# Ordering between the TensorE norm-sum matmuls and the ScalarE reads of the shared NORM bank in the stick-breaking loop

A Trainium2 kernel in raw Bass, reviewed for correctness before it was run.

## The reference

~~~python
import math
import jax, jax.numpy as jnp
from jax import lax
import numpy as np
D_MODEL = 1024
BATCH = 1
SEQ = 512
DEPTH = 2
BLOCK_Q = 128
EPS = 1e-6
SB_HEADS = 8
SB_HEAD_DIM = 64
MLA_HEADS = 8
MLA_Q_LORA = 256
MLA_KV_LORA = 128
MLA_NOPE = 64
MLA_ROPE = 32
MLA_V = 64
ROPE_THETA = 10000.0
DSA_HEADS = 8
DSA_HEAD_DIM = 64
IDX_HEADS = 8
IDX_DIM = 32
TOPK_MAX = 256
REL_BUCKETS = 32
REL_MAX_DIST = 128
N_BRANCH = 3
BRANCH_WIDTH = 512
IN_SIZES = (SB_HEADS * SB_HEAD_DIM, SB_HEADS * SB_HEAD_DIM, SB_HEADS * SB_HEAD_DIM,
            MLA_Q_LORA, MLA_KV_LORA, MLA_ROPE,
            DSA_HEADS * DSA_HEAD_DIM, DSA_HEAD_DIM, DSA_HEAD_DIM,
            IDX_HEADS * IDX_DIM, IDX_DIM, IDX_HEADS,
            BRANCH_WIDTH, BRANCH_WIDTH, BRANCH_WIDTH,
            N_BRANCH * D_MODEL)
D_IN = sum(IN_SIZES)
kernel_name = 'hybrid_sb_mla_dsa_gated_block'
def _split_points(sizes):
    pts, acc = [], 0
    for s in sizes[:-1]:
        acc += s
        pts.append(acc)
    return pts
def rms_norm(x, g):
    xf = x.astype(jnp.float32)
    y = xf * lax.rsqrt(jnp.mean(xf * xf, axis=-1, keepdims=True) + EPS)
    return (y * g.astype(jnp.float32)).astype(x.dtype)
def apply_rope(x, cos, sin):
    xf = x.astype(jnp.float32)
    x1, x2 = xf[..., : MLA_ROPE // 2], xf[..., MLA_ROPE // 2:]
    return jnp.concatenate([x1 * cos - x2 * sin, x2 * cos + x1 * sin], axis=-1).astype(x.dtype)
def t5_bucket(dist):
    n = jnp.maximum(dist, 0)
    exact = REL_BUCKETS // 2
    nf = jnp.maximum(n, 1).astype(jnp.float32)
    large = exact + (jnp.log(nf / exact) / math.log(REL_MAX_DIST / exact)
                     * (REL_BUCKETS - exact)).astype(jnp.int32)
    large = jnp.minimum(large, REL_BUCKETS - 1)
    return jnp.where(n < exact, n, large)
def stick_breaking_attention(q, k, v):
    B, S, H, dh = q.shape
    kf, vf = k.astype(jnp.float32), v.astype(jnp.float32)
    key_idx = jnp.arange(S)
    def block(n):
        start = n * BLOCK_Q
        qb = lax.dynamic_slice_in_dim(q, start, BLOCK_Q, axis=1).astype(jnp.float32)
        z = jnp.einsum('bqhd,bkhd->bhqk', qb, kf) * (dh ** -0.5)
        q_idx = start + jnp.arange(BLOCK_Q)
        mask = key_idx[None, :] < q_idx[:, None]
        log_1m = jnp.where(mask, jax.nn.log_sigmoid(-z), 0.0)
        csum = jnp.cumsum(log_1m, axis=-1)
        log_a = jax.nn.log_sigmoid(z) + csum[..., -1:] - csum
        a = jnp.where(mask, jnp.exp(log_a), 0.0)
        return jnp.einsum('bhqk,bkhd->bqhd', a, vf)
    out = lax.map(block, jnp.arange(S // BLOCK_Q))
    return out.transpose(1, 0, 2, 3, 4).reshape(B, S, H * dh).astype(q.dtype)
def causal_softmax_attention(q, k, v, scale):
    B, S, H, _ = q.shape
    dv = v.shape[-1]
    kf, vf = k.astype(jnp.float32), v.astype(jnp.float32)
    key_idx = jnp.arange(S)
    def block(n):
        start = n * BLOCK_Q
        qb = lax.dynamic_slice_in_dim(q, start, BLOCK_Q, axis=1).astype(jnp.float32)
        logits = jnp.einsum('bqhd,bkhd->bhqk', qb, kf) * scale
        q_idx = start + jnp.arange(BLOCK_Q)
        mask = key_idx[None, :] <= q_idx[:, None]
        p = jax.nn.softmax(jnp.where(mask, logits, -jnp.inf), axis=-1)
        return jnp.einsum('bhqk,bkhd->bqhd', p, vf)
    out = lax.map(block, jnp.arange(S // BLOCK_Q))
    return out.transpose(1, 0, 2, 3, 4).reshape(B, S, H * dv).astype(q.dtype)
_gather_rows = jax.vmap(lambda a, i: a[i])
def dsa_attention(q, k, v, ix_q, ix_k, ix_w, positions, rel_bias):
    B, S, H, dh = q.shape
    topk = min(TOPK_MAX, S // 4)
    ixk = ix_k.astype(jnp.float32)
    key_idx = jnp.arange(S)
    def block(n):
        start = n * BLOCK_Q
        q_idx = start + jnp.arange(BLOCK_Q)
        iq = lax.dynamic_slice_in_dim(ix_q, start, BLOCK_Q, axis=1).astype(jnp.float32)
        iw = lax.dynamic_slice_in_dim(ix_w, start, BLOCK_Q, axis=1).astype(jnp.float32)
        s_idx = jax.nn.relu(jnp.einsum('bqhd,bkd->bqhk', iq, ixk) * (IDX_DIM ** -0.5))
        score = jnp.einsum('bqh,bqhk->bqk', iw * (IDX_HEADS ** -0.5), s_idx)
        score = jnp.where(key_idx[None, None, :] <= q_idx[None, :, None], score, -jnp.inf)
        _, sel = lax.top_k(score, topk)
        valid = sel <= q_idx[None, :, None]
        kg = _gather_rows(k, sel).astype(jnp.float32)
        vg = _gather_rows(v, sel).astype(jnp.float32)
        qb = lax.dynamic_slice_in_dim(q, start, BLOCK_Q, axis=1).astype(jnp.float32)
        logits = jnp.einsum('bqhd,bqkd->bqhk', qb, kg) * (dh ** -0.5)
        pq = lax.dynamic_slice_in_dim(positions, start, BLOCK_Q, axis=1)
        pk = _gather_rows(positions, sel)
        bias = rel_bias.astype(jnp.float32)[t5_bucket(pq[:, :, None] - pk)]
        logits = logits + jnp.moveaxis(bias, -1, 2)
        p = jax.nn.softmax(jnp.where(valid[:, :, None, :], logits, -jnp.inf), axis=-1)
        return jnp.einsum('bqhk,bqkd->bqhd', p, vg)
    out = lax.map(block, jnp.arange(S // BLOCK_Q))
    return out.transpose(1, 0, 2, 3, 4).reshape(B, S, H * dh).astype(q.dtype)
def hybrid_layer(x, positions, cos, sin, norm_g, w_in, q_norm_g, kv_norm_g, w_uq, w_ukv,
                 mla_q_g, mla_k_g, dsa_q_g, dsa_k_g, rel_bias, gate_b, w_branch, w_out):
    B, S, D = x.shape
    h = rms_norm(x, norm_g)
    proj = h @ w_in
    (sa_q, sa_k, sa_v, c_q, c_kv, k_pe, ds_q, ds_k, ds_v, ix_q, ix_k, ix_w,
     z_a, z_b, z_c, g) = jnp.split(proj, _split_points(IN_SIZES), axis=-1)
    y_a = stick_breaking_attention(sa_q.reshape(B, S, SB_HEADS, SB_HEAD_DIM),
                                   sa_k.reshape(B, S, SB_HEADS, SB_HEAD_DIM),
                                   sa_v.reshape(B, S, SB_HEADS, SB_HEAD_DIM))
    q_b = (rms_norm(c_q, q_norm_g) @ w_uq).reshape(B, S, MLA_HEADS, MLA_NOPE + MLA_ROPE)
    kv_b = (rms_norm(c_kv, kv_norm_g) @ w_ukv).reshape(B, S, MLA_HEADS, MLA_NOPE + MLA_V)
    k_nope, v_b = kv_b[..., :MLA_NOPE], kv_b[..., MLA_NOPE:]
    k_b = jnp.concatenate([k_nope, jnp.broadcast_to(k_pe[:, :, None, :], (B, S, MLA_HEADS, MLA_ROPE))], axis=-1)
    q_b = rms_norm(q_b, mla_q_g)
    k_b = rms_norm(k_b, mla_k_g)
    c4, s4 = cos[:, :, None, :], sin[:, :, None, :]
    q_b = jnp.concatenate([q_b[..., :MLA_NOPE], apply_rope(q_b[..., MLA_NOPE:], c4, s4)], axis=-1)
    k_b = jnp.concatenate([k_b[..., :MLA_NOPE], apply_rope(k_b[..., MLA_NOPE:], c4, s4)], axis=-1)
    y_b = causal_softmax_attention(q_b, k_b, v_b, (MLA_NOPE + MLA_ROPE) ** -0.5)
    y_c = dsa_attention(rms_norm(ds_q.reshape(B, S, DSA_HEADS, DSA_HEAD_DIM), dsa_q_g),
                        rms_norm(ds_k, dsa_k_g), ds_v,
                        ix_q.reshape(B, S, IDX_HEADS, IDX_DIM), ix_k, ix_w,
                        positions, rel_bias)
    branches = jnp.stack([y_a * jax.nn.silu(z_a), y_b * jax.nn.silu(z_b), y_c * jax.nn.silu(z_c)], axis=2)
    up = jnp.einsum('bsnc,ncd->bsnd', branches, w_branch)
    gates = jax.nn.sigmoid(g.reshape(B, S, N_BRANCH, D) + gate_b)
    merged = jnp.sum(gates * up, axis=2)
    return x + merged @ w_out
def setup_inputs(seed: int = 0) -> dict:
    key = jax.random.key(seed)
    ks = jax.random.split(key, 17)
    f32 = jnp.float32
    def nrm(k, shape, scale):
        return jax.random.normal(k, shape, f32) * scale
    def gain(k, shape):
        return 1.0 + 0.02 * jax.random.normal(k, shape, f32)
    x = jax.random.normal(ks[0], (BATCH, SEQ, D_MODEL), f32)
    offset = jax.random.randint(ks[1], (BATCH, 1), 0, 1024, dtype=jnp.int32)
    positions = offset + jnp.arange(SEQ, dtype=jnp.int32)[None, :]
    return {
        'x': x,
        'positions': positions,
        'norm_g': gain(ks[2], (DEPTH, D_MODEL)),
        'w_in': nrm(ks[3], (DEPTH, D_MODEL, D_IN), D_MODEL ** -0.5),
        'mla_q_norm_g': gain(ks[4], (DEPTH, MLA_Q_LORA)),
        'mla_kv_norm_g': gain(ks[5], (DEPTH, MLA_KV_LORA)),
        'mla_w_uq': nrm(ks[6], (DEPTH, MLA_Q_LORA, MLA_HEADS * (MLA_NOPE + MLA_ROPE)), MLA_Q_LORA ** -0.5),
        'mla_w_ukv': nrm(ks[7], (DEPTH, MLA_KV_LORA, MLA_HEADS * (MLA_NOPE + MLA_V)), MLA_KV_LORA ** -0.5),
        'mla_q_g': gain(ks[8], (DEPTH, MLA_NOPE + MLA_ROPE)),
        'mla_k_g': gain(ks[9], (DEPTH, MLA_NOPE + MLA_ROPE)),
        'dsa_q_g': gain(ks[10], (DEPTH, DSA_HEAD_DIM)),
        'dsa_k_g': gain(ks[11], (DEPTH, DSA_HEAD_DIM)),
        'rel_bias': nrm(ks[12], (REL_BUCKETS, DSA_HEADS), 0.5),
        'gate_b': nrm(ks[13], (DEPTH, N_BRANCH, D_MODEL), 0.02),
        'w_branch': nrm(ks[14], (DEPTH, N_BRANCH, BRANCH_WIDTH, D_MODEL), BRANCH_WIDTH ** -0.5),
        'w_out': nrm(ks[15], (DEPTH, D_MODEL, D_MODEL), D_MODEL ** -0.5),
    }
def reference(x, positions, norm_g, w_in, mla_q_norm_g, mla_kv_norm_g, mla_w_uq, mla_w_ukv,
              mla_q_g, mla_k_g, dsa_q_g, dsa_k_g, rel_bias, gate_b, w_branch, w_out):
    half = MLA_ROPE // 2
    inv_freq = ROPE_THETA ** (-(jnp.arange(half, dtype=jnp.float32) * 2.0) / MLA_ROPE)
    ang = positions.astype(jnp.float32)[..., None] * inv_freq
    cos, sin = jnp.cos(ang), jnp.sin(ang)
    for l in range(DEPTH):
        x = hybrid_layer(x, positions, cos, sin, norm_g[l], w_in[l], mla_q_norm_g[l], mla_kv_norm_g[l],
                         mla_w_uq[l], mla_w_ukv[l], mla_q_g[l], mla_k_g[l], dsa_q_g[l], dsa_k_g[l],
                         rel_bias, gate_b[l], w_branch[l], w_out[l])
    return x
_drawn_inputs = setup_inputs
def setup_inputs(seed=0):
    import zlib
    import numpy as np
    out = dict(_drawn_inputs(seed))
    spreads = {}
    factors = {'norm_g': 3.956,
     'mla_q_norm_g': 8.0,
     'mla_kv_norm_g': 8.0,
     'mla_q_g': 8.0,
     'mla_k_g': 8.0,
     'dsa_q_g': 8.0,
     'dsa_k_g': 8.0,
     'gate_b': 8.0}
    for name, (base, spread) in spreads.items():
        noise = np.random.default_rng([zlib.crc32(name.encode()), seed]).standard_normal(out[name].shape)
        drawn = base * np.exp(spread * noise) if base else spread * noise
        out[name] = __import__('jax').numpy.asarray(drawn.astype(out[name].dtype))
    for name, factor in factors.items():
        out[name] = (out[name] * factor).astype(out[name].dtype)
    return out
~~~

## The kernel before

This version failed with a data race:

~~~text
PsumBankConflict: PSUM bank conflict (core 0): PE WRITE(bank6) and the earlier Activation READ(bank6) both use PSUM bank 6, partitions 0-31, and nothing orders them: the earlier instruction is Activation instruction #239 and engine PE is only synchronized with Activation instructions through #237. Two engines may not access one 2048-byte PSUM bank within the same 32-partition quadrant at the same time, reads included and whether or not their bytes overlap (here partitions 0-127 on Activation and 0-127 on PE): the bank is one single-ported RAM per partition and the hardware does not arbitrate. On trn2 the NEFF runs to completion and NRT reports TRAINIUM_NC_ERROR_TYPE_PSUM_COLLISION (NRT_EXEC_COMPLETED_WITH_ERR, code 1004), a colliding read can return corrupted data and a colliding Activation or DVE write is mostly dropped; measured for every pairing of a PE write, an Activation read or write and a DVE read or write in one block, clean across quadrants and across banks. Order the two with a semaphore wait, or put them on different banks. (neuron-cc's scheduler fences such pairs, in a pass concourse does not run; Tile serializes the accesses to each PSUM bank.)
Prior Instruction I-4860 : ACT Activation wait:S[norm_sum]>=7 out=[dt.float32@norm_rs_86_set:[[512, 128], [1, 512]]] in=[dt.float32@bank6_set:[[512, 128], [1, 512]], dt.float32@stat_58_set+60:[[64, 128], [1, 1]], 0.015625, 0] func=ActivationFunctionType.Ln  update:S[act_evac]++1
[cut]
~~~

Parts that the change does not touch are left out, as marked.

~~~python
from contextlib import ExitStack
import math
import numpy as np
import concourse.bass as bass
from concourse import mybir
ALU = mybir.AluOpType
ACT = mybir.ActivationFunctionType
F32 = mybir.dt.float32
F32R = mybir.dt.float32r
BF16 = mybir.dt.bfloat16
I32 = mybir.dt.int32
AX_X = mybir.AxisListType.X
P = 128
D = 1024
S = 512
DEPTH = 2
KT = D // P
ST = S // P
HEADS = 8
HD = 64
NOPE, ROPE = 64, 32
QK = NOPE + ROPE
Q_LORA, KV_LORA = 256, 128
IDX_DIM = 32
TOPK = min(256, S // 4)
BUCKETS, MAX_DIST = 32, 128
BW = 512
EPS = 1e-6
THETA = 10000.0
SIZES = dict(sa_q=512, sa_k=512, sa_v=512, c_q=Q_LORA, c_kv=KV_LORA, k_pe=ROPE, ds_q=512, ds_k=HD,
             ds_v=HD, ix_q=HEADS * IDX_DIM, ix_k=IDX_DIM, ix_w=HEADS, z=3 * BW, g=3 * D)
COL = {}
# ... lines 33 to 36 left out
D_IN = _at
SLAB = 2 * P
SMALL = P + HD + HEADS
MASKED = -1e30
TAKEN = -3e38
CLIP = 30.0
STICK_SCALE = HD ** -0.5
OFF = [P * (t * (t + 1) // 2) for t in range(ST)]
SOFF = [P * (t * ST - t * (t - 1) // 2) for t in range(ST)]
STRIPS = P * ST * (ST + 1) // 2
# ... lines 47 to 53 left out
def constants():
# ... lines 55 to 71 left out
    cols[:, 0] = np.tile(bucket_thresholds(), P // BUCKETS)
    cols[64:, 1] = np.tile(inv, 4)
# ... lines 74 to 77 left out
N_MATS = 8
# ... lines 79 to 87 left out
SLABS = slab_plan()
NS = len(SLABS)
SLAB_NO = {n: i for i, n in enumerate(SLABS)}
RAW, RING = 2, 2
INDEX_UNITS = [(h, t) for h in range(HEADS) for t in range(1, ST)]
N_STICK = HEADS * ST
N_SOFT = 2 * HEADS * ST
S_RING, T_RING = 2, 2
T_LAG, AV_LAG = 3, 5
DVE_SLABS = SLABS[8:16]
PR, PTR = 4, 4
SPLIT_Z = {N_SOFT // 2 + 8: ("z0_0", 0), N_SOFT // 2 + 10: ("z0_0", 1),
           N_SOFT // 2 + 12: ("z0_1", 0), N_SOFT // 2 + 14: ("z0_1", 1)}
FILL = {1: "c_kv", 3: "sa_q2", 5: "ds_k", 7: "sa_q3", 9: "ds_q0", 11: "sa_k2", 13: "ds_q1", 15: "sa_k3",
        18: "c_q0", 21: "c_q1", 25: "ds_q2", 27: "ds_q3"}
NORMED = [FILL[i] for i in sorted(FILL) if not FILL[i].startswith("sa")]
FILL_SPLIT = {"ds_q0": 5, "sa_k1": 7, "c_q": 13, "ds_q1": 17, "uq": 22, "ukv": 27}
CQ_SPLIT = 25
SEQ = (2, 3, 0, 1)
FIRST_LOADS = 8
BIAS_OUT = 4
N_GAINS = 7
# ... lines 110 to 119 left out
def build(nc, x, positions, norm_g, w_in, q_norm_g, kv_norm_g, w_uq, w_ukv, mla_q_g, mla_k_g,
# ... lines 121 to 123 left out
    with ctx:
        def signal(name):
            signals[name] = Signal(ctx.enter_context(nc.semaphore(name)), name, known)
# ... lines 127 to 129 left out
        ctx.enter_context(nc.sbuf_tensor("arena", [P, arena_bytes // 4], F32))
# ... lines 131 to 230 left out
        bank = [ctx.enter_context(nc.psum_tensor(f"bank{i}", [P, S], F32)) for i in range(8)]
        NORM, Y = 6, 7
# ... lines 233 to 292 left out
        first_in = [ctx.enter_context(nc.semaphore(f"first_in{i}")) for i in range(2)]
        arrived = ctx.enter_context(nc.semaphore("arrived"))
        cleared = ctx.enter_context(nc.semaphore("cleared"))
# ... lines 296 to 310 left out
        TILE = {t: i for i, t in enumerate(dense_tiles)}
# ... lines 312 to 503 left out
            return bank[2 + S_RING + u % T_RING]
        def turned_copied(u):
            return probs_t_ready[soft_units[u][0]].at(u)
        def copy_parts(e, h):
            e.wait_ge(*ix_taken.at(h))
            copy = e.copy if h % 2 == 0 else e.tensor_copy
            copy(ix_q[:, h, :], bank[6 + h % 2][:, :]).then_inc(*ix_parts[h % 2].tick(h))
        @block.tensor
        def _(pe):
            pe.wait_ge(*consts_in.at("take"))
            for G in range(S // 16):
                w = P * (G // 8 + 1)
                if G >= 8:
                    pe.wait_ge(*bias_evac.at(G - 8))
                for g4 in range(4):
                    g = 4 * G + g4
                    pe.wait_ge(*(reach_pool if on_pool(g) else reach_ready).at(g))
                    mm = pe.matmul(bank[G % 8][32 * g4:32 * g4 + 32, 0:w], step_f[:, 0:32],
                                   reach[:, g % 8, 0:w], start=True, stop=True)
                    mm.then_inc(*bias_mm.tick(g))
            meet(pe, 1)
            with pe.Fori(0, DEPTH) as l:
                def use(name):
                    pe.wait_ge(*lo_signal(name).at(name))
                def tile_bank(tile):
                    i = TILE[tile]
                    if i >= 2:
                        sig, key = reader(dense_tiles[i - 2])
                        pe.wait_ge(*sig.at(key))
                    return bank[i % 2]
                def three(out_ap, terms, start=True, stop=True):
                    n = len(terms)
                    for i, (lh, ll, rh, rl) in enumerate(terms):
                        pe.matmul(out_ap, lh, rh, start=start and i == 0, stop=False)
                        pe.matmul(out_ap, lh, rl, start=False, stop=False)
                        mm = pe.matmul(out_ap, ll, rh, start=False, stop=stop and i == n - 1)
                    return mm
                def project(tile, name, a, m, width=2 * P, part=None):
                    b = bank[TILE[tile] % 2] if part == 1 else tile_bank(tile)
                    ks = range(KT) if part is None else range(part * KT // 2, (part + 1) * KT // 2)
                    return three(b[0:m, :], [(hslab(name, k, a, a + m, True, width), hslab(name, k, a, a + m, False, width),
                                              h_hi[:, k, :], h_lo[:, k, :]) for k in ks], start=not part, stop=part != 0)
                for i in range(2 * ST):
                    s, j = i // 2, i % 2
                    for k in range(4):
                        mm = pe.transpose(bank[i][:, k * P:(k + 1) * P],
                                          xn[:, s, (4 * j + k) * P:(4 * j + k + 1) * P], eye)
                    mm.then_inc(*x_turned.tick(i))
                pe.wait_ge(*h_lo_done.at(7))
                project("k_pe", "small", 0, P, SMALL).then_inc(*dense.tick("k_pe"))
                for s in range(ST):
                    b = tile_bank(f"nat{s}")
                    q = slice(s * P, (s + 1) * P)
                    mm = three(b[:, 0:SMALL - P], [(h_hi[:, k, q], h_lo[:, k, q], hslab("small", k, P, SMALL, True, SMALL),
                                                    hslab("small", k, P, SMALL, False, SMALL)) for k in range(KT)])
                    mm.then_inc(*dense.tick(f"nat{s}"))
                pe.wait_ge(*dve_evac.at("ix_k"))
                pe.matmul(bank[5][:, :], take[0:2 * IDX_DIM, 2 * P:3 * P], ix_k_low[0:2 * IDX_DIM, :], start=True, stop=True
                          ).then_inc(*ix_taken.tick("key"))
                use("ix_q")
                for j in range(2):
                    project(f"ix_q{j}", "ix_q", j * P, P).then_inc(*dense.tick(f"ix_q{j}"))
                def take_heads(hs):
                    for h in hs:
                        r = slice(IDX_DIM * (h % 4), IDX_DIM * (h % 4) + IDX_DIM)
                        if h >= 2:
                            pe.wait_ge(*ix_parts[h % 2].at(h - 2))
                        pe.matmul(bank[6 + h % 2][:, :], take[r, 0:P], ix_q_hi[r, h // 4, :], start=True, stop=False)
                        pe.matmul(bank[6 + h % 2][:, :], take[r, P:2 * P], ix_q_lo[r, h // 4, :], start=False, stop=True
                                  ).then_inc(*ix_taken.tick(h))
                def index_scores(group):
                    for u in range(4 * group, 4 * group + 4):
                        h, t = INDEX_UNITS[u]
                        if u >= 4:
                            pe.wait_ge(*ix_relu_done.at(u - 4))
                        pe.wait_ge(*ix_parts[h % 2].at(h))
                        if u == 0:
                            pe.wait_ge(*dve_evac.at("ix_k parts"))
                        pe.matmul(bank[2 + u % 4][:, 0:P * (t + 1)], ix_q[:, h, t * P:(t + 1) * P],
                                  ix_k[:, 0:P * (t + 1)], start=True, stop=True).then_inc(*ix_mm.tick(u))
                use("sa_q0")
                project("sa_q0", "sa_q0", 0, P, part=0)
                pe.wait_ge(*dve_evac.at("ix_q1"))
                take_heads((0, 1))
                project("sa_q0", "sa_q0", 0, P, part=1).then_inc(*dense.tick("sa_q0"))
                take_heads((2, 3))
                index_scores(0)
                project("sa_q1", "sa_q0", P, P, part=0)
                index_scores(1)
                take_heads((4, 5))
                project("sa_q1", "sa_q0", P, P, part=1).then_inc(*dense.tick("sa_q1"))
                index_scores(2)
                take_heads((6, 7))
                use("sa_k0")
                project("sa_k0", "sa_k0", 0, P, part=0)
                index_scores(3)
                project("sa_k0", "sa_k0", 0, P, part=1).then_inc(*dense.tick("sa_k0"))
                index_scores(4)
                project("sa_k1", "sa_k0", P, P, part=0)
                index_scores(5)
                project("sa_k1", "sa_k0", P, P, part=1).then_inc(*dense.tick("sa_k1"))
                pe.wait_ge(*ix_relu_done.at(len(INDEX_UNITS) - 1))
                for j in range(2):
                    use(f"sa_v{j}")
                    for s in range(ST):
                        q = slice(s * P, (s + 1) * P)
                        mm = three(bank[2 + s][:, :],
                                   [(h_hi[:, 4 * j + k, q], h_lo[:, 4 * j + k, q], hslab(f"sa_v{j}", k, 0, S, True, S),
                                     hslab(f"sa_v{j}", k, 0, S, False, S)) for k in range(4)],
                                   start=j == 0, stop=j == 1)
                        mm.then_inc(*dense.tick("sa_v", j, s))
                pe.wait_ge(*act_evac.at("sa_k1"))
                units = [(h, kt) for h in range(HEADS) for kt in reversed(range(ST))]
                place_of = {"c_kv": ("ckv_dsk", 0), "ds_k": ("ckv_dsk", P), "c_q0": ("c_q", 0), "c_q1": ("c_q", P)}
                for part in ("sa_q", "sa_k", "ds_q"):
                    for j in range(4):
                        place_of[f"{part}{j}"] = (f"{part}{j // 2}", (j % 2) * P)
                def norm(tile, weights, src, start=True, stop=True, k=P):
                    mm = pe.matmul(bank[NORM][:, :], weights[0:k, :], src[0:k, :], start=start, stop=stop)
                    mm.then_inc(*norm_sum.tick(tile))
                def z_of(u):
                    h, kt = units[u]
                    b, w, r = bank[2 + u % 4], S - kt * P, slice(HD * (h % 2), HD * (h % 2) + HD)
                    if kt == ST - 1 and h in (4, 6):
                        pe.wait_ge(*act_evac.at(f"sa_k{h // 2}"))
                        pe.wait_ge(*act_evac.at(f"sa_q{h // 2}"))
                    if u >= 4:
                        pe.wait_ge(*stick_prob.at(u - 4))
                    elif u < 4:
                        pe.wait_ge(*act_evac.at("sa_v", u))
                    pe.matmul(b[:, 0:w], sa_k[r, h // 2, kt * P:(kt + 1) * P], sa_q[r, h // 2, kt * P:S],
                              start=True, stop=True).then_inc(*stick_z.tick(u))
                def suffix_of(u):
                    h, kt = units[u]
                    b, w = bank[2 + u % 4], S - kt * P
                    pe.wait_ge(*sp_masked.at(u))
                    pe.matmul(b[:, 0:w], suffix, sp[:, h % 2, SOFF[kt]:SOFF[kt] + w], start=False,
                              stop=kt == ST - 1, skip_group_check=True)
                    mm = None
                    for later in range(kt + 1, ST):
                        wl = S - later * P
                        mm = pe.matmul(b[:, (later - kt) * P:w], all_later, sp[:, h % 2, SOFF[later]:SOFF[later] + wl],
                                       start=False, stop=later == ST - 1, skip_group_check=True)
                    return mm
                def pv_of(u):
                    h, kt = units[u]
                    w = S - kt * P
                    pe.wait_ge(*prob_masked.at(u))
                    if kt == ST - 1 and h % 2 == 0 and h:
                        pe.wait_ge(*y_out["stick"].at(h // 2 - 1))
                    pe.matmul(bank[Y][HD * (h % 2):HD * (h % 2) + HD, kt * P:S], sa_v[:, kt, h * HD:(h + 1) * HD],
                              stick_a[:, u % 2, 0:w], start=kt == ST - 1, stop=kt == 0,
                              skip_group_check=True).then_inc(*pv_done.tick("stick", u))
                uq = [w[:, SLAB_NO["uq"] % RING, 0:16 * P].rearrange("p (c h n) -> p c h n", c=2, h=HEADS) for w in (w_hi, w_lo)]
                ukv = [w[:, SLAB_NO["ukv"] % RING, 0:HEADS * P].rearrange("p (h n) -> p h n", h=HEADS) for w in (w_hi, w_lo)]
                def values_b(s):
                    b = t_bank(s)
                    q = slice(s * P, (s + 1) * P)
                    if s >= T_RING:
                        pe.wait_ge(*act_evac.at(f"v_b{s - T_RING}"))
                    else:
                        pe.wait_ge(*stick_prob.at(N_STICK - 1))
                    three(b[:, :], [(ckv_hi[:, q], ckv_lo[:, q], ukv[0][:, :, NOPE:P], ukv[1][:, :, NOPE:P])]
                          ).then_inc(*dense.tick(f"v_b{s}"))
                def prep_q(h):
                    if h == 0:
                        use("uq")
                        pe.wait_ge(*dve_evac.at("c_q1lo"))
                    b = tile_bank(f"qh{h}")
                    three(b[:, :], [(uq[0][:, c, h, :], uq[1][:, c, h, :], cq_hi[:, c, :], cq_lo[:, c, :]) for c in range(2)]
                          ).then_inc(*dense.tick(f"qh{h}"))
                def prep_k(h):
                    if h == 0:
                        use("ukv")
                    b = tile_bank(f"kh{h}")
                    three(b[0:NOPE, :], [(ukv[0][:, h, 0:NOPE], ukv[1][:, h, 0:NOPE], ckv_hi[:, :], ckv_lo[:, :])]
                          ).then_inc(*dense.tick(f"kh{h}"))
                def norm_q(h):
                    pe.wait_ge(*act_evac.at(f"qh{h}sq"))
                    norm(f"qh{h}", first_qk, q_sq)
                def norm_k(h):
                    pe.wait_ge(*act_evac.at(f"kh{h}sq"))
                    pe.wait_ge(*act_evac.at(f"qh{h}ln"))
                    norm(f"kh{h}", ones, k_sq, k=QK)
                for i in range(len(units) + 3):
                    if i < len(units):
                        z_of(i)
                    if 0 <= i - 2 < len(units):
                        u = i - 2
                        h, kt = units[u]
                        if kt == ST - 1:
                            pe.wait_ge(*sp_masked.at(u))
                            pe.matmul(bank[2 + u % 4][:, 0:P], suffix, sp[:, h % 2, SOFF[kt]:SOFF[kt] + P], start=False,
                                      stop=True, skip_group_check=True).then_inc(*stick_sum.tick(u))
                        else:
                            suffix_of(u).then_inc(*stick_sum.tick(u))
                    if 0 <= i - 3 < len(units):
                        pv_of(i - 3)
                    if FILL.get(i - 2) in NORMED:
                        tile = FILL[i - 2]
                        pe.wait_ge(*act_evac.at(tile + "sq"))
                        if tile == "c_q0":
                            norm(tile, ones, norm_sq, True, False)
                        elif tile == "c_q1":
                            norm(tile, ones, norm_sq, False, True)
                        else:
                            norm(tile, ones if tile == "c_kv" else per_head, norm_sq)
                    if i in FILL:
                        tile = FILL[i]
                        name, a = place_of[tile]
                        if a == 0:
                            use(name)
                        project(tile, name, a, P).then_inc(*dense.tick(tile))
                    if i == 29:
                        prep_q(0)
                    if i == 31:
                        prep_k(0)
                    if i == 32:
                        norm_q(0)
                    if i == 33:
                        norm_k(0)
                    if i == 34:
                        prep_q(1)
                def s_of(u):
                    br, h, t = soft_units[u]
                    b, w = s_bank(u), P * (t + 1)
                    q = slice(t * P, (t + 1) * P)
                    if u >= S_RING:
                        p_br = soft_units[u - S_RING][0]
                        pe.wait_ge(*(probs_exp if p_br == "mla" else row_max).at(u - S_RING))
                    else:
                        pe.wait_ge(*stick_prob.at(N_STICK - 1))
                    if br == "mla":
                        if t == 0:
                            pe.wait_ge(*dve_evac.at(f"qh{h}rope"))
                            pe.wait_ge(*pool_work.at(f"kh{h}rope"))
                            pe.wait_ge(*dve_evac.at(f"kh{h}"))
                        pe.matmul(b[:, 0:w], q_head[:, h % 2, q], k_head[:, h % 2, 0:w], start=True, stop=True)
                        mm = pe.matmul(b[:, w - P:w], big_eye[:, :], causal[:, :], start=False, stop=True, skip_group_check=True)
                    else:
                        if h == 0 and t == 0:
                            pe.wait_ge(*dve_evac.at("ds_q3"))
                            pe.wait_ge(*topk.at("chosen", ST - 1))
                        r = slice(HD * (h % 2), HD * (h % 2) + HD)
                        pe.matmul(b[:, 0:w], ds_q[r, h // 2, q], ds_k[r, 0:w], start=True, stop=True)
                        m = causal[:, :] if t == 0 else chosen[:, OFF[t]:OFF[t] + w]
                        mm = pe.matmul(b[:, 0:w], big_eye[:, :], m, start=False, stop=True, skip_group_check=True)
                    mm.then_inc(*logits.tick(u))
                def t_of(u):
                    br, h, t = soft_units[u]
                    pe.wait_ge(*probs_normed.at(u))
                    if u >= T_RING:
                        pe.wait_ge(*turned_copied(u - T_RING))
                    else:
                        pe.wait_ge(*act_evac.at(f"v_b{ST - T_RING + u}"))
                    for k in range(t + 1):
                        mm = pe.transpose(t_bank(u)[:, k * P:(k + 1) * P], probs[:, u % PR, k * P:(k + 1) * P], eye)
                    mm.then_inc(*probs_turned.tick(u))
                def av_of(u):
                    br, h, t = soft_units[u]
                    pe.wait_ge(*turned_copied(u))
                    if t == 0 and h % 2 == 0:
                        if h:
                            pe.wait_ge(*y_out[br].at(h // 2 - 1))
                        elif br == "dsa":
                            pe.wait_ge(*y_out["mla"].at(3))
                    for k in range(t + 1):
                        v = v_b[:, k, h * HD:(h + 1) * HD] if br == "mla" else ds_v[:, k, :]
                        mm = pe.matmul(bank[Y][HD * (h % 2):HD * (h % 2) + HD, t * P:(t + 1) * P], v,
                                       probs_t[:, u % PTR, k * P:(k + 1) * P], start=k == 0, stop=k == t)
                    mm.then_inc(*pv_done.tick("soft", u))
                for i in range(N_SOFT + AV_LAG):
                    if i < N_SOFT:
                        s_of(i)
                        if i < 2:
                            if i == 0:
                                pe.wait_ge(*y_out["stick"].at(3))
                            values_b(2 * i)
                            values_b(2 * i + 1)
                        br, h, t = soft_units[i]
                        if br == "mla" and h + 1 < HEADS:
                            if t == 0:
                                prep_k(h + 1)
                            if t == 2 and h + 2 < HEADS:
                                prep_q(h + 2)
                    if 0 <= i - T_LAG < N_SOFT:
                        t_of(i - T_LAG)
                    if i < N_SOFT and br == "mla" and h + 1 < HEADS:
                        if i == 0:
                            norm_q(1)
                        if t == 1:
                            norm_k(h + 1)
                        if t == 3 and h + 2 < HEADS:
                            norm_q(h + 2)
                    if 0 <= i - AV_LAG < N_SOFT:
                        av_of(i - AV_LAG)
                ups = 0
                for n in range(3):
                    for m in range(4):
                        if m % 2 == 0:
                            use(f"z{n}_{m // 2}")
                        project(f"z{n}_{m}", f"z{n}_{m // 2}", (m % 2) * P, P).then_inc(*dense.tick(f"z{n}_{m}"))
                    for half in range(2):
                        for m in range(4):
                            if m % 2 == 0:
                                use(f"g{n}_{2 * half + m // 2}")
                            project(f"g{n}_{4 * half + m}", f"g{n}_{2 * half + m // 2}", (m % 2) * P, P
                                    ).then_inc(*dense.tick(f"g{n}_{4 * half + m}"))
                        use(f"up{n}_{half}")
                        for m in range(4):
                            if n == 0 and half == 0 and m == 0:
                                pe.wait_ge(*y_out["dsa"].at(3))
                                pe.wait_ge(*row_max.at(N_SOFT - 1))
                            if ups >= 2:
                                sig, event = gated(ups - 2)
                                pe.wait_ge(*sig.at(*event))
                            if half == 0 and m == 0:
                                pe.wait_ge(*branch.at(f"z{n}_3lo"))
                            name = f"up{n}_{half}"
                            three(bank[2 + ups % 2][:, :],
                                  [(hslab(name, k, m * P, (m + 1) * P, True, S), hslab(name, k, m * P, (m + 1) * P, False, S),
                                    br_hi[:, k, :], br_lo[:, k, :]) for k in range(4)]).then_inc(*up_done.tick(ups))
                            ups += 1
                for c in range(2):
                    for j in range(2):
                        use(f"out{c}_{j}")
                        if c == 0:
                            pe.wait_ge(*merge.at("lo", 4 * j + 3))
                        for s in SEQ:
                            if j == 0 and c == 1:
                                pe.wait_ge(*x_new.at(0, s))
                            elif j == 0 and s < 2:
                                pe.wait_ge(*up_gated.at(ups - 2 + s))
                            q = slice(s * P, (s + 1) * P)
                            name = f"out{c}_{j}"
                            three(bank[2 + s][:, :],
                                  [(m_hi[:, 4 * j + k, q], m_lo[:, 4 * j + k, q], hslab(name, k, 0, S, True, S),
                                    hslab(name, k, 0, S, False, S)) for k in range(4)],
                                  start=j == 0, stop=j == 1).then_inc(*out_mm.tick(c, j, s))
                meet(pe, l + 2)
        @block.scalar
        def _(e):
            def next_start(e, setup=False):
                stats = setup_stat if setup else x_stat
                for s in SEQ:
                    sq, ln, rs = (stat[:, i + s:i + s + 1] for i in (0, 4, 8))
                    e.wait_ge(*(x_in.at("x", ST - 1) if setup else x_new.at(1, s)))
                    e.activation(x_sq[:, :], x_sb[:, s, :], ACT.Square, accum_out=sq).then_inc(*stats.tick("sq", s))
                    e.wait_ge(*stats.at("sq", s))
                    e.activation(ln, sq, ACT.Ln, bias=stat[:, 60:61], scale=1.0 / D).then_inc(*stats.tick("ln", s))
                    e.wait_ge(*stats.at("ln", s))
                    e.activation(rs, ln, ACT.Exp, scale=-0.5).then_inc(*stats.tick("rs", s))
            def first_hi(e, setup=False):
                e.wait_ge(first_in[0], 16 * FIRST_LOADS)
                if not setup:
                    e.wait_ge(*out_mm.at(1, 0, 1))
                n = slab_size(SLABS[0])
                e.copy(w_hi[:, 0, 0:n], raw[:, 0, 0:n]).then_inc(*(setup_stat if setup else x_stat).tick("first_hi"))
            def load_gains(e):
                with nc.allow_non_contiguous_dma(reason="one gain per partition, once"):
                    def column(i, rows, src):
                        e.dma_start(gains[rows, :, i:i + 1], src.rearrange("l (p o) -> p l o", o=1)
                                    ).then_inc(*gains_in.tick(i, rows.start, by=16))
                    column(0, slice(0, P), kv_norm_g)
                    column(1, slice(0, P), q_norm_g[:, 0:P])
                    column(2, slice(0, P), q_norm_g[:, P:2 * P])
                    for i, g in ((3, mla_q_g), (4, mla_k_g)):
                        column(i, slice(0, QK), g)
                        column(i, slice(QK, QK + 16), g[:, NOPE + 16:QK])
                        column(i, slice(QK + 16, P), g[:, NOPE:NOPE + 16])
                    for i, g in ((5, dsa_q_g), (6, dsa_k_g)):
                        column(i, slice(0, HD), g)
                        column(i, slice(HD, P), g)
                    for ll in range(DEPTH):
                        for n in range(3):
                            e.dma_start(gains[:, ll, N_GAINS + 8 * n:N_GAINS + 8 + 8 * n],
                                        gate_b[ll, n].rearrange("(m p) -> p m", p=P)
                                        ).then_inc(*gains_in.tick("b", ll, n, by=16))
            e.preload_act_table_set("natural_log_exp_and_others")
            e.wait_ge(*setup_dve.at("c0"))
            for G in range(S // 16):
                w = P * (G // 8 + 1)
                if G == 4:
                    next_start(e, True)
                if G == 8:
                    first_hi(e, True)
                    load_gains(e)
                if G == S // 32 + 4:
                    e.wait_ge(*setup_dve.at("angle"))
                    e.activation(ang[64:P, :], turns[64:P, :], ACT.Sin).then_inc(*cos_done.tick("sin"))
                    e.preload_act_table_set("natural_log_exp_and_others")
                e.wait_ge(*bias_mm.at(4 * G + 3))
                if G >= BIAS_OUT:
                    e.wait_ge(*bias_stored[G % BIAS_OUT].at(G - BIAS_OUT))
                e.copy(bias_out[:, G % BIAS_OUT, 0:w], bank[G % 8][:, 0:w]).then_inc(*bias_evac.tick(G))
            meet(e, 1)
            with e.Fori(0, DEPTH) as l:
                def hi(s, part=None):
                    split_hi(e, SLABS[s], part)
                for i in range(2 * ST):
                    s, j = i // 2, i % 2
# ... lines 905 to 945 left out
                def rs_of(tile, n, dst, scale=1.0):
                    e.wait_ge(*norm_sum.at(tile))
                    e.activation(dst, bank[NORM][:, :], ACT.Ln, bias=stat[:, 60:61], scale=1.0 / n
                                 ).then_inc(*act_evac.tick(tile + "ln"))
                    e.wait_ge(*act_evac.at(tile + "ln"))
                    b = 0.0 if scale == 1.0 else stat[:, 61:62] if scale == HD ** -0.5 else stat[:, 62:63]
                    e.activation(dst, dst, ACT.Exp, scale=-0.5, bias=b).then_inc(*act_evac.tick(tile + "rs"))
# ... lines 953 to 973 left out
                for i in range(len(units) + 5):
                    if i < len(units):
# ... lines 976 to 979 left out
                        e.wait_ge(*stick_exp.at("exp", i))
                        e.activation(v, v, ACT.Ln, bias=1.0).then_inc(*stick_exp.tick("ln", i))
                    if 0 <= i - 2 < len(units):
                        u = i - 2
# ... lines 984 to 993 left out
                    tile = FILL.get(i - 1)
                    if tile in NORMED:
                        if tile == "ds_q2":
                            e.wait_ge(*dve_evac.at("c_q1lo"))
                        e.wait_ge(*dense.at(tile))
                        k = NORMED.index(tile)
                        if k:
                            e.wait_ge(*norm_sum.at(NORMED[k - 1]))
                        e.activation(norm_sq[:, :], dbank(tile)[:, :], ACT.Square).then_inc(*act_evac.tick(tile + "sq"))
                    elif tile:
# ... lines 1004 to 1016 left out
                    tile = FILL.get(i - 3)
                    if tile in NORMED and tile != "c_q0":
                        k = NORMED.index(tile)
                        if k:
                            prev = NORMED[k - 1] if NORMED[k - 1] != "c_q0" else NORMED[k - 2]
                            e.wait_ge(*dve_evac.at(prev))
                        n = {"c_kv": KV_LORA, "c_q1": Q_LORA}.get(tile, HD)
                        rs_of(tile, n, norm_rs[:, :], HD ** -0.5 if tile.startswith("ds_q") else 1.0)
                    if i == 4:
# ... lines 1026 to 1112 left out
        def _(e):
# ... lines 1114 to 1180 left out
            with e.Fori(0, DEPTH) as l:
# ... lines 1182 to 1246 left out
                units = [(h, kt) for h in range(HEADS) for kt in reversed(range(ST))]
                gain_of = {"c_kv": 0, "ds_k": 6, "c_q0": 1, "c_q1": 2}
                def normed(tile, dst, rs):
                    g = gain_of.get(tile, 5)
# ... lines 1251 to 1267 left out
                for i in range(len(units) + 5):
# ... lines 1269 to 1272 left out
                    if 0 <= i - 1 < len(units):
                        u = i - 1
                        h, kt = units[u]
                        w = S - kt * P
                        e.wait_ge(*stick_exp.at("ln", u))
                        if h >= 2:
                            e.wait_ge(*stick_sum.at(4 * (h - 2) + 3))
# ... lines 1280 to 1303 left out
                    tile = FILL.get(i - 3)
                    if tile in NORMED and tile != "c_q0":
                        e.wait_ge(*act_evac.at(tile + "rs"))
                        if tile == "c_kv":
                            normed(tile, norm_out[:, :], norm_rs[:, :])
                        elif tile == "ds_k":
                            normed(tile, ds_k[:, :], norm_rs[:, :])
                        elif tile == "c_q1":
                            normed("c_q0", cq_out[0][:, :], norm_rs[:, :])
                            normed("c_q1", cq_out[1][:, :], norm_rs[:, :])
                        else:
                            normed(tile, ds_q[:, int(tile[-1]), :], norm_rs[:, :])
# ... lines 1316 to 1397 left out
                for c in range(2):
                    for s in SEQ:
# ... lines 1400 to 1402 left out
                        if c == 1 and s != SEQ[0]:
                            next_start(e, SEQ[SEQ.index(s) - 1], x_stat, dve_stat)
                next_start(e, SEQ[-1], x_stat, dve_stat)
                meet(e, l + 2)
# ... lines 1407 to 1478 left out
_INS = ["x", "positions", "norm_g", "w_in", "mla_q_norm_g", "mla_kv_norm_g", "mla_w_uq", "mla_w_ukv",
        "mla_q_g", "mla_k_g", "dsa_q_g", "dsa_k_g", "rel_bias", "gate_b", "w_branch", "w_out"]
def program(nc, arrays, known):
    args = [nc.dram_tensor(n, a.shape, mybir.dt.from_np(a.dtype), kind="ExternalInput").ap() for n, a in arrays.items()]
    out = nc.dram_tensor("out_dram", (1, S, D), F32, kind="ExternalOutput").ap()
    bias_dram = nc.dram_tensor("bias_dram", (HEADS, S, S), F32).ap()
# ... lines 1485 to 1496 left out
~~~

## The change

The norm sums of the tiles in `NORMED` all go through one PSUM bank, `bank[NORM]`. ScalarE reads each sum with a `Ln` activation before TensorE writes the next one. The change makes TensorE wait for the previous tile's `ln` event before it starts a new sum. It exempts `c_q1`, which accumulates onto the sum of `c_q0`, so the two groups of the 256-wide query share one read.

~~~diff
--- before.py
+++ after.py
@@ -700,8 +700,11 @@
                     if 0 <= i - 3 < len(units):
                         pv_of(i - 3)
                     if FILL.get(i - 2) in NORMED:
                         tile = FILL[i - 2]
+                        k = NORMED.index(tile)
+                        if k and tile != "c_q1":
+                            pe.wait_ge(*act_evac.at(NORMED[k - 1] + "ln"))
                         pe.wait_ge(*act_evac.at(tile + "sq"))
                         if tile == "c_q0":
                             norm(tile, ones, norm_sq, True, False)
                         elif tile == "c_q1":
~~~

## The check

The check is the build for the chip, then a run in the instruction-level simulator with its race detector on. The run must end, and the outputs must be finite and agree with the reference within bounds. The ways it can end:

A. it passes
B. a data race: two accesses to the same memory (SBUF, PSUM or DRAM) that nothing orders, a PSUM bank conflict among them
C. a semaphore race: a wait that different increments can meet, or an increment or clear that is not ordered with a wait and can change what the wait sees
D. deadlock or hang: instructions wait on each other for ever, whether the build finds the cycle, the simulator stops, or the run times out
E. NaN or inf turns up in an output or on the way
F. wrong values: finite, but they differ from the reference by more than the check allows
G. a read of memory that was never written or still holds another tile's data, or an access out of bounds
H. the build refuses the kernel: no space, an operand or instruction that the hardware rules do not allow, or a check of the builder such as low-precision accumulation
I. the chip stops the program with an error

## The review, before the run

**Reported conflict.** The failing ScalarE instruction is a `Ln` that waits on `norm_sum>=7`, with scale 1/64. `NORMED` is c_kv, ds_k, ds_q0, ds_q1, c_q0, c_q1, ds_q2, ds_q3, so tick 7 is `ds_q2` and the colliding write is `norm("ds_q3")`.

A tile at FILL index f is squared in ScalarE iteration f+1, summed in TensorE iteration f+2 and read by `rs_of` in ScalarE iteration f+3. For ds_q2 (25) and ds_q3 (27), both the square of ds_q3 and the `Ln` of ds_q2 fall in ScalarE iteration 28, square first. The old wait on `ds_q3sq` therefore did not cover the `Ln`. The new `pe.wait_ge(*act_evac.at(NORMED[k - 1] + "ln"))` does.

**Other pairs on bank 6 in this loop.** These are next square against previous `ln`, by ScalarE iteration:
- ds_k: 6 against 4.
- ds_q0: 10 against 8.
- ds_q1: 14 against 12.
- c_q0: 19 against 16.
- ds_q2: 26 against 24.

All were already ordered through the square, and the new wait is redundant there.

**Keys.** `rs_of` ticks `tile + "ln"` for every normed tile except c_q0. The only tile whose predecessor is c_q0 is c_q1, which `tile != "c_q1"` skips. ds_q2 asks for `c_q1ln`, which exists. The skip is right because c_q1 runs with `start=False` and nothing reads bank 6 between the two sums.

**Deadlock.** The tightest case is TensorE iteration 29 waiting for ScalarE iteration 28.
- In iteration 28 the shown waits on other engines are `dense.at("ds_q3")` (TensorE 27), `norm_sum.at("ds_q2")` (TensorE 27) and `dve_evac.at("c_q1")` (VectorE 24). The unit work of that iteration should need z of 28 and the suffix of 26, both from TensorE 28.
- Nothing shown there needs TensorE 29. The first reader of `norm_sum.at("ds_q3")` is `rs_of` in ScalarE iteration 30.
- `prep_q(0)` in the same TensorE iteration appears to reuse the dense bank of ds_q2. It then already waits for VectorE's normalisation, which follows the same `Ln`, so the new edge adds little.

**Semaphore counts.** The shown `act_evac` ticks come from ScalarE in program order. Waiting for `ds_q2ln` and then the lower-valued `ds_q3sq` is harmless. `norm_k` already uses two waits on this semaphore. Both Fori trips emit the same body, and the change adds no increments.

**Single buffers.** `norm_sq` is overwritten only after `norm_sum.at(NORMED[k - 1])`. `norm_rs` is overwritten only after `dve_evac.at(prev)`, with c_q0 stepped over. Both hold for the close pair.

**Scope of names.** The new local `k` shadows nothing that is read later. The `norm` helper has its own parameter `k`, and the comprehensions and helper loops have their own.

**Numerics, shapes and reads.** No operand, flag or layout changes. Banks 0 and 1 are still handed over by `tile_bank`, which waits for the reader two tiles back.

**Least trusted place.** This is the handover of bank 6 after the changed block, which the earlier run never reached. `norm_q(0)` in TensorE iteration 32 waits only for `qh0sq`, and that wait covers the `Ln` of ds_q3 if the square follows `ds_q3ln` (ScalarE iteration 30). Later, `norm_q(h)` relies on `qh{h}sq` following `kh{h-1}ln` in ScalarE order.

Those ScalarE lines are left out. The distance from `prep_q(0)` at 29 to `norm_q(0)` at 32 suggests a square at 31, or at 30 after the `rs_of` block, which would be safe. `norm_k` has an explicit `qh{h}ln` wait, so the author considered order there. The PSUM page of the Trainium skill treats any two engines on one bank and quadrant as a collision, reads included, so a wrong order there would be another B.

**Chances.** A 0.68, B 0.16, C 0.02, D 0.05, E 0.01, F 0.04, G 0.02, H 0.01, I 0.01.

Forecast: A

## The result

The version passed the check.

## Why

The earlier run decides the main point. It stopped on a `PsumBankConflict` over bank 6. The same kernel with one more TensorE wait passes the build, the race detector and the comparison.

**The pair that collided.** The reported reader is a `Ln` activation with `wait:S[norm_sum]>=7` and scale 0.015625, which is 1/64. In sorted `FILL` order the seventh name in `NORMED` is `ds_q2`, so the read is its `rs_of`. The next TensorE write to `bank[NORM]` in code order is `norm("ds_q3")`.
- `ds_q2` is filled at 25, so its `Ln` is issued in ScalarE iteration 28 (`FILL.get(i - 3)`).
- `ds_q3` is filled at 27, so its `Square` is also issued in ScalarE iteration 28 (`FILL.get(i - 1)`), and that block stands earlier.

The old guard, `pe.wait_ge(*act_evac.at(tile + "sq"))`, could therefore be met before the `Ln` had read the bank. The tool says the same: the read is Activation instruction #239, and TensorE was synchronized only through #237.

**What orders it now.** `pe.wait_ge(*act_evac.at(NORMED[k - 1] + "ln"))` names the event that the reader itself raises on completion, `.then_inc(*act_evac.tick(tile + "ln"))`. `ln` is late enough: the following `Exp` works on `dst` in SBUF and does not touch bank 6.

**The other pairs.** Each later `Square` comes at least two ScalarE iterations after the previous `Ln` (6 against 4, 10 against 8, 14 against 12, 19 against 16, 26 against 24). The square wait already covered them.

**The exemption.** `rs_of` is skipped for `c_q0`, so no shown line ticks `c_q0ln`. Only `c_q1` has `c_q0` as its predecessor, and `if k and tile != "c_q1"` leaves it out. No shown line reads bank 6 between those two sums, and the second is issued with `start=False`.

**No cycle.** On ScalarE, the `Ln` of `ds_q2` in iteration 28 waits for `norm_sum.at("ds_q2")`, which TensorE raises in iteration 27. On TensorE, the new wait stands in iteration 29, after that increment. In the shown lines ScalarE first needs the sum of `ds_q3` in iteration 30.

**Slips that would have broken it (not run).**
- Waiting on `tile + "ln"` would close a cycle of waits for a tile such as ds_k. In TensorE order the wait would stand before `norm(tile)`; in ScalarE order that `Ln` stands after a wait for `norm_sum.at(tile)`. Each would wait for the other.
- Waiting on `NORMED[k - 1] + "sq"` would leave the conflict, since that event precedes the `Ln` too.
- Without the `c_q1` exemption the code would ask for `c_q0ln`. How `Signal` treats a name that no shown line ticks is not shown.

**Not settled.** The ScalarE lines that square `qh0` and the later heads are left out. The pass shows that bank 6 is handed over safely there, but not by which line. The printed tool message is cut before the full TensorE record, so naming `ds_q3` as the writer rests on code order.

## On a chip

The ordering rests on a semaphore that the reading `Ln` raises on completion, which the Trainium skill's PSUM page gives as the right form of guard for a bank. The same skill's ScalarE page measures `Exp` up to 165 ULP off on trn2 for inputs in [1,2); nothing shown says whether the simulator reproduces the chip's table values, so the numerical margin on a chip is open.

## The review in hindsight

The review was right. The deciding step was placing square, sum and read at f+1, f+2 and f+3 and finding that for 25 and 27 "both the square of ds_q3 and the `Ln` of ds_q2 fall in ScalarE iteration 28, square first". That explained why the old wait failed, and why the new one covers exactly the missing edge.

It then checked two ways in which an added wait can go wrong. It checked that the awaited key is really ticked, with `c_q0` as the exception, and that no shown wait up to the awaited read needs TensorE iteration 29.

Its largest remaining doubt, the handover to `norm_q(0)`, concerned ScalarE lines that are left out. Giving B a share of 0.16 there was fair, and the pass resolved it.

## What to carry to other kernels

When a PSUM bank is reused, wait on the completion event of the instruction that reads it, or of a compute instruction that stands behind it in the same engine's program order, not on another event of the same engine that merely tends to come later. A software-pipelined schedule with uneven spacing can put that other event first: here only the pair two iterations apart, with square and read in one iteration, was exposed. For an added wait, check that every awaited key is ticked for every member of the list, and that neither the awaited instruction nor anything ahead of it on its engine needs, directly or through another engine, something that the waiting engine issues afterwards.
